# A change to a kernel

A Trainium2 kernel in Tile. Each change is traced through the code before it is run; then its result is given, and at the end why.

## The inputs

From the reference program:

~~~python
D_MODEL = 1024
BATCH = 1
SEQ = 256
DEPTH = 2
CHUNK = 64
Q_BLOCK = 128
N_A_LAYERS = DEPTH // 2
N_B_LAYERS = DEPTH - N_A_LAYERS
DIFF_HEADS = 8
DIFF_HEAD_DIM = D_MODEL // (2 * DIFF_HEADS)
DIFF_V_DIM = 2 * DIFF_HEAD_DIM
SB_HEADS = 16
SB_HEAD_DIM = D_MODEL // SB_HEADS
PEER_HEADS = 8
PEER_N_KEYS = 128
PEER_N_EXPERTS = PEER_N_KEYS * PEER_N_KEYS
PEER_TOPK = 16
PEER_QUERY_DIM = 128
PEER_HALF = PEER_QUERY_DIM // 2
PEER_TOKEN_BLOCK = 128
ROPE_THETA = 10000.0
LN_EPS = 1e-5
RMS_EPS = 1e-5
DEEPNORM_ALPHA = (2.0 * DEPTH) ** 0.25
DEEPNORM_BETA = (8.0 * DEPTH) ** -0.25
DEPTH_2 = 1
N_HEADS = 8
HEAD_DIM = D_MODEL // N_HEADS
ATTN_WIDTH = N_HEADS * HEAD_DIM
ROT_DIM = HEAD_DIM // 4
ROPE_THETA_2 = 500000.0
MOBA_BLOCK = 256
MOBA_TOPK = 3
Q_CHUNK = 32
LRU_WIDTH = D_MODEL
LRU_BLOCKS = 4
LRU_BLOCK_WIDTH = LRU_WIDTH // LRU_BLOCKS
CONV_WIDTH = 4
LRU_C = 8.0
D_FF = 4 * D_MODEL
NORM_EPS = 1e-6
MASK_VALUE = -1e30
_drawn_inputs = setup_inputs
def setup_inputs(seed=0):
    out = dict(first_inputs(seed))
    for name, value in second_inputs(seed + 1).items():
        if name != "x":
            out[name + "_2"] = value
    return out
def setup_inputs(seed=0):
    import zlib
    import numpy as np
    out = dict(_drawn_inputs(seed))
    spreads = {}
    factors = {'subln_g_a': 3.643, 'conv_b_2': 2.686, 'b_rg_a_2': 49.081, 'b_rg_i_2': 23.731}
    for name, (base, spread) in spreads.items():
        noise = np.random.default_rng([zlib.crc32(name.encode()), seed]).standard_normal(out[name].shape)
        drawn = base * np.exp(spread * noise) if base else spread * noise
        out[name] = jnp.asarray(drawn.astype(out[name].dtype))
    for name, factor in factors.items():
        out[name] = (out[name] * factor).astype(out[name].dtype)
    return out
~~~

## The kernel

This version passes the check below. Parts that the changes do not touch are left out, as marked.

~~~python
import math
from contextlib import ExitStack
import numpy as np
import concourse.bass as bass
import concourse.tile as tile
from concourse import mybir
F32 = mybir.dt.float32
F32R = mybir.dt.float32r
F16 = mybir.dt.float16
U16 = mybir.dt.uint16
I32 = mybir.dt.int32
AF = mybir.ActivationFunctionType
ALU = mybir.AluOpType
AX = mybir.AxisListType
P = 128
D = 1024
T = 256
NB = 2
KD = D // P
ALPHA = (2.0 * 2) ** 0.25
NEG = -1e30
LOWEST = -3.4028234663852886e38
GSCALE = 2.0 ** 14
PQ_EVERY = 6
PARTS = 3
DEFER = 6
ROUTE_US = 1.45
GSPLIT = 112
class Stream:
    def __init__(self, nc, raw, parts, srcs, ahead, split_ahead):
        self.nc, self.raw, self.parts, self.srcs = nc, raw, parts, srcs
        self.ahead, self.split_ahead = ahead, split_ahead
        self.loaded, self.cut, self.used = [], [], 0
        self.own = {}
    def load(self, upto):
        while len(self.loaded) < min(upto, len(self.srcs)):
            i = len(self.loaded)
            t = self.raw.tile([P, 1024], F32, tag="raw", name=f"raw{i}")
            self.nc.sync.dma_start(t, self.srcs[i])
            self.loaded.append(t)
    def split(self, upto, oldest):
        while len(self.cut) < min(upto, len(self.srcs)):
            i = len(self.cut)
            if i in self.own:
                pool, n = self.own[i], f"d{i}"
            else:
                if sum(j not in self.own for j in range(oldest, i + 1)) > PARTS:
                    return
                pool, n = self.parts, ""
            self.load(i + 1)
            raw = self.loaded[i]
            hi = pool.tile([P, 1024], F32R, tag="hi" + n, name=f"hi{i}")
            lo = pool.tile([P, 1024], F32R, tag="lo" + n, name=f"lo{i}")
            self.nc.scalar.copy(hi, raw)
            self.nc.vector.tensor_sub(lo, raw, hi)
            self.loaded[i] = None
            self.cut.append((hi, lo))
    def next(self, held=0):
        i = self.used
        self.used += 1
        self.load(i + 1 + self.ahead)
        self.split(i + 1 + self.split_ahead, i - held)
        got = self.cut[i]
        self.cut[i] = None
        return got
    def keep(self, first, count, pool):
        for i in range(self.used + first, self.used + first + count):
            assert i >= len(self.cut)
            self.own[i] = pool
class Background:
    def __init__(self):
        self.live, self.owed, self.taken = [], {}, 0
    def add(self, gen):
        self.live.append(gen)
    def two_banks(self):
        while self.taken == 2:
            yield
        self.taken += 1
    def tick(self, budget=0.0):
        self.taken = 0
        for g in list(self.live):
            spent = self.owed.pop(g, 0.0)
            while spent < budget or budget == 0.0:
                try:
                    cost = next(g)
                except StopIteration:
                    self.live.remove(g)
                    break
                if cost is None or budget == 0.0:
                    spent = budget
                    break
                spent += cost
            if g in self.live:
                self.owed[g] = spent - budget
    def drain(self):
        while self.live:
            self.tick()
class Kernel:
    def __init__(self, tc, ctx, a):
        self.tc, self.ctx, self.a = tc, ctx, a
        self.nc = tc.nc
        self.bg = Background()
        self.const = ctx.enter_context(tc.tile_pool(name="const", bufs=1))
        self.psp = ctx.enter_context(tc.tile_pool(name="psp", bufs=1, space=bass.MemoryType.PSUM))
        self.dram = ctx.enter_context(tc.tile_pool(name="dram", bufs=1, space=bass.MemoryType.DRAM))
        raw = ctx.enter_context(tc.tile_pool(name="raw", bufs=3))
        parts = ctx.enter_context(tc.tile_pool(name="parts", bufs=PARTS))
        self.st = Stream(self.nc, raw, parts, self.plan(), 2, 2)
        self.n = 0
        c = self.const
        self.xh = c.tile([P, KD, T], F32R, tag="xh", name="xh")
        self.xl = c.tile([P, KD, T], F32R, tag="xl", name="xl")
        self.ident = c.tile([P, P], F32, tag="ident", name="ident")
        self.nc.sync.dma_start(self.ident, a["c_ident"])
    def ps(self, tag):
        self.n += 1
        return self.psp.tile([P, 512], F32, tag=tag, name=f"ps_{tag}{self.n}", bufs={"acc": 4, "h": 2, "m": 2}[tag])
    def mm3(self, out, lh, ll, rh, rl, start, stop):
        mm = self.nc.tensor.matmul
        mm(out, lh, rh, start=start, stop=False)
        mm(out, lh, rl, start=False, stop=False)
        mm(out, ll, rh, start=False, stop=stop)
    def part(self, hi, lo, src):
        self.nc.scalar.copy(hi, src)
        self.nc.vector.tensor_sub(lo, src, hi)
    def proj_t(self, xh, xl):
        hi, lo = self.st.next()
        hi = hi.rearrange("p (k n) -> p k n", k=KD)
        lo = lo.rearrange("p (k n) -> p k n", k=KD)
        o = self.ps("h")[:, :T]
        for k in range(KD):
            self.mm3(o, hi[:, k], lo[:, k], xh[:, k], xl[:, k], k == 0, k == KD - 1)
        return o
    def mm_n(self, acc, xh, xl, hi, lo, start, stop):
        mm = self.nc.tensor.matmul
        for x, w, a, b in ((xh, hi, start, False), (xh, lo, False, False), (xl, hi, False, stop)):
            for half in range(2):
                mm(acc[half], x, w[:, half * 512 : half * 512 + 512], start=a, stop=b)
    def proj_n(self, xh, xl, count, pool, ready=None):
        defer = min(DEFER, count - 2)
        self.st.keep(count - defer, defer, pool)
        acc, held = None, []
# ... lines 143 to 146 left out
                acc = [[self.ps("acc") for _ in range(2)] for _ in range(NB)]
# ... lines 148 to 158 left out
        return acc
    def proj_half(self, xh, xl, dst):
        acc = [self.ps("h") for _ in range(NB)]
        mm = self.nc.tensor.matmul
        for j in range(4):
            hi, lo = self.st.next()
            for k in range(2):
                kk = 2 * j + k
                w = slice(k * 512, k * 512 + 512)
                for b in range(NB):
                    t = slice(b * P, b * P + P)
                    self.mm3(acc[b], xh[:, kk, t], xl[:, kk, t], hi[:, w], lo[:, w], kk == 0, kk == KD - 1)
            if j < 3:
                self.bg.tick()
        for b in range(NB):
            self.nc.scalar.copy(dst[:, b], acc[b])
        self.bg.tick()
    def rsqrt(self, pool, out, v, eps, scale=1.0):
        nc = self.nc
        x, y, z = (pool.tile([P, 1], F32, tag=f"rs_{c}", name=f"rs{c}{self.n}") for c in "xyz")
        self.n += 1
        nc.vector.tensor_scalar(x, v, scale, eps, ALU.mult, ALU.add)
        nc.vector.tensor_scalar(y.bitcast(I32), x.bitcast(I32), 1, None, ALU.logical_shift_right)
        nc.vector.tensor_scalar(y.bitcast(I32), y.bitcast(I32), -1.0, 1597463007.0, ALU.mult, ALU.add)
        for i in range(3):
            nc.vector.scalar_tensor_tensor(z, y, y, x, ALU.mult, ALU.mult)
            nc.vector.tensor_scalar(z, z, -0.5, 1.5, ALU.mult, ALU.add)
            nc.vector.tensor_tensor(out if i == 2 else y, y, z, ALU.mult)
    def bcast(self, pool, src, tag):
        t = pool.tile([P, D], F32, tag=tag, name=f"{tag}{self.n}")
        self.n += 1
        self.nc.sync.dma_start(t, src.unsqueeze(0).to_broadcast([P, D]))
        return t
    def gains(self, pool, tag, *srcs):
        t = pool.tile([P, len(srcs), D], F32, tag=tag, name=f"gains{self.n}")
        self.n += 1
        for i, src in enumerate(srcs):
            self.nc.sync.dma_start(t[:, i], src.unsqueeze(0).to_broadcast([P, D]))
        return [t[:, i] for i in range(len(srcs))]
    def transposed(self, b, src):
        for h in range(2):
            ps = self.ps("m")
            for j in range(4):
                k = h * 4 + j
                self.nc.tensor.transpose(ps[:, j * P : j * P + P], src[:, k * P : k * P + P], self.ident)
            v = ps.rearrange("p (k t) -> p k t", k=4)
            sl = (slice(None), slice(h * 4, h * 4 + 4), slice(b * P, b * P + P))
            self.part(self.xh[sl], self.xl[sl], v)
    def ln_stats(self, pool, b, acc, x):
        nc = self.nc
        y = pool.tile([P, D], F32, tag="ln_y", name=f"lny{self.n}", bufs=2)
        st = pool.tile([P, 2, 6], F32, tag="ln_s", name=f"lns{self.n}", bufs=2)
        mv = pool.tile([P, 2], F32, tag="ln_m", name=f"lnm{self.n}", bufs=2)
        r = pool.tile([P, 1], F32, tag="ln_r", name=f"lnr{self.n}", bufs=2)
# ... lines 213 to 220 left out
    def ln_apply(self, out, y, mean, r, g, beta):
        for h in range(2):
            s = slice(h * 512, h * 512 + 512)
            self.nc.vector.scalar_tensor_tensor(y[:, s], y[:, s], mean, g[:, s], ALU.subtract, ALU.mult)
            self.nc.vector.scalar_tensor_tensor(out[:, s], y[:, s], r, beta[:, s], ALU.mult, ALU.add)
    def layer_norm(self, pool, acc, x, g, beta, after=None):
        self.ln_apply(x[:, 0], *self.ln_stats(pool, 0, acc[0], x), g, beta)
        u0 = after(0) if after else x[:, 0]
        s1 = self.ln_stats(pool, 1, acc[1], x)
        self.transposed(0, u0)
        self.ln_apply(x[:, 1], *s1, g, beta)
        self.transposed(1, after(1) if after else x[:, 1])
# ... lines 233 to 246 left out
        for half in range(2):
# ... lines 248 to 252 left out
    def plan_peer(self, layer):
        a, out, n = self.a, [], 0
        for i in range(P):
            if i % PQ_EVERY == 0 and n < 8:
                out.append(a["peer_w_q"][layer * 8 + n])
                n += 1
            out.append(a["peer_u"][layer, i])
        return out + [a["peer_v"][layer, i] for i in range(P)]
    def layer0(self, pool_x):
        nc, tc, a = self.nc, self.tc, self.a
        with ExitStack() as ctx:
            one = ctx.enter_context(tc.tile_pool(name="l0", bufs=1))
            two = ctx.enter_context(tc.tile_pool(name="l0b", bufs=2))
            nc.scalar.preload_act_table_set("natural_log_exp_and_others")
            xt = one.tile([P, KD, T], F32, tag="xt", name="xt0")
            for i in range(4):
                nc.scalar.dma_start(xt[:, 2 * i : 2 * i + 2], a["xT"][:, 2 * i : 2 * i + 2])
                if i == 0:
                    self.st.load(1)
                self.part(self.xh[:, 2 * i : 2 * i + 2], self.xl[:, 2 * i : 2 * i + 2], xt[:, 2 * i : 2 * i + 2])
            self.st.split(2, 0)
            cos = one.tile([P, T], F32, tag="cos", name="cos0")
            sin = one.tile([P, T], F32, tag="sin", name="sin0")
            nc.sync.dma_start(cos, a["c_cos"])
            nc.sync.dma_start(sin, a["c_sin"])
            ones = one.tile([P, P], F32, tag="ones", name="ones0")
            nc.gpsimd.memset(ones, 1.0 / P)
            eps = one.tile([P, 1], F32, tag="eps", name="eps0")
            nc.gpsimd.memset(eps, 1e-5)
            lp = one.tile([P, 4, 64], F32, tag="lp", name="lp0")
            nc.sync.dma_start(lp.rearrange("p a b -> p (a b)"), a["lam"].unsqueeze(0).to_broadcast([P, 256]))
            gcol = one.tile([P, 1], F32, tag="gcol", name="gcol0")
            nc.sync.dma_start(gcol, a["subln"])
            nc.vector.tensor_scalar(gcol, gcol, 0.8, None, ALU.mult)
            lprod = one.tile([P, 2, 64], F32, tag="lprod", name="lprod0")
            ls = one.tile([P, 2], F32, tag="ls", name="ls0")
            lam = one.tile([P, 1], F32, tag="lamc", name="lam0")
            nc.vector.tensor_tensor(lprod, lp[:, 0:4:2], lp[:, 1:4:2], ALU.mult)
            nc.vector.tensor_reduce(ls, lprod, AX.X, ALU.add)
            nc.scalar.activation(ls, ls, AF.Exp)
            nc.vector.tensor_tensor(lam, ls[:, 0:1], ls[:, 1:2], ALU.subtract)
            nc.vector.tensor_scalar(lam, lam, 0.8 - 0.6 * math.exp(0.0), None, ALU.add)
            x = pool_x.tile([P, NB, D], F32, tag="x", name="x0")
            oh = one.tile([P, KD, T], F32R, tag="oh", name="oh0")
            ol = one.tile([P, KD, T], F32R, tag="ol", name="ol0")
            v = one.tile([P, NB, D], F32, tag="v", name="v0")
            halves, past, done = set(), set(), set()
            def rope(ab):
                mc = two.tile([P, 2, T], F32, tag="mc", name=f"mc{self.n}")
                ms = two.tile([P, 2, T], F32, tag="ms", name=f"ms{self.n}")
                r = two.tile([P, 2, T], F32, tag="rr", name=f"rr{self.n}", bufs=4)
                self.n += 1
                nc.gpsimd.tensor_tensor(mc, ab, cos.unsqueeze(1).to_broadcast([P, 2, T]), ALU.mult)
                nc.vector.tensor_tensor(ms, ab, sin.unsqueeze(1).to_broadcast([P, 2, T]), ALU.mult)
                yield
                nc.vector.tensor_tensor(r[:, 0], mc[:, 0], ms[:, 1], ALU.subtract)
                nc.vector.tensor_tensor(r[:, 1], mc[:, 1], ms[:, 0], ALU.add)
                yield r
            def scores(q, k):
                s = [self.ps("acc") for _ in range(4)]
                for qb in range(NB):
                    for ab in range(2):
                        for m in range(4):
                            rows = slice(32 * m, 32 * m + 32)
                            nc.tensor.matmul(
                                s[m][:, P * qb : P * qb + P * (qb + 1)],
                                q[rows, ab, qb * P : qb * P + P],
                                k[rows, ab, : P * (qb + 1)],
                                start=ab == 0,
                                stop=ab == 1,
                                tile_position=(32 * m, 0),
                            )
                return s
            def head(h, s):
                blocks = (slice(0, P), slice(P, 3 * P))
                p = two.tile([P, 2, 3 * P], F32, tag="p", name=f"p{h}", bufs=3)
                aa = two.tile([P, 3, P], F32, tag="aa", name=f"aa{h}", bufs=3)
                mx = two.tile([P, 2, 2], F32, tag="mx", name=f"mx{h}", bufs=4)
                sm = two.tile([P, 2, 2], F32, tag="sm", name=f"sm{h}", bufs=4)
                for m in range(2):
                    late = s[m][:64, 64:448].rearrange("p (a b) -> p a b", b=64)[:, 0:5:4]
                    nc.vector.memset(late, NEG)
                    for qb in range(NB):
                        nc.vector.tensor_reduce(mx[:, qb, m : m + 1], s[m][:, blocks[qb]], AX.X, ALU.max)
                nc.vector.tensor_scalar(mx, mx, -0.125, None, ALU.mult)
                for m in range(2):
                    for qb in range(NB):
# ... lines 340 to 362 left out
                ast = two.tile([P, 3 * P], F32, tag="ast", name=f"ast{h}", bufs=6)
                nc.scalar.copy(ast, at[:, : 3 * P])
                yield
                while h // 4 not in halves:
                    yield
                yield from self.bg.two_banks()
                o = self.ps("m")[:, :T]
                dv = slice(h * P, h * P + P)
                nc.tensor.matmul(o, v[:, 0, dv], ast[:, :T], start=True, stop=False)
                nc.tensor.matmul(o[:, P:T], v[:, 1, dv], ast[:, T:], start=False, stop=True)
                yield
                sq = two.tile([P, T], F32, tag="sq", name=f"sq{h}")
                of = two.tile([P, T], F32, tag="of", name=f"of{h}")
                nc.scalar.activation(sq, o, AF.Square)
                nc.scalar.copy(of, o)
                yield
                yield from self.bg.two_banks()
                ms = self.ps("m")[:, :T]
                nc.tensor.matmul(ms, ones, sq, start=True, stop=True)
                yield
                rs = two.tile([P, T], F32, tag="rs", name=f"rs{h}")
                nc.scalar.activation(rs, ms, AF.Ln, bias=eps)
                nc.scalar.activation(rs, rs, AF.Exp, scale=-0.5)
                nc.vector.scalar_tensor_tensor(of, of, gcol, rs, ALU.mult, ALU.mult)
                yield
                self.part(oh[:, h], ol[:, h], of)
                done.add(h)
            def group(g, qab, kab):
                parts = [rope(qab), rope(kab)]
                for r in parts:
                    next(r)
                yield
                q, k = (next(r) for r in parts)
                yield
                s = scores(q, k)
                self.bg.add(head(2 * g, s[:2]))
                self.bg.add(head(2 * g + 1, s[2:]))
            def qk_group(g):
                qab = two.tile([P, 2, T], F32, tag="qab", name=f"qab{g}")
                kab = two.tile([P, 2, T], F32, tag="kab", name=f"kab{g}")
                for i in range(4):
                    o = self.proj_t(self.xh, self.xl)
                    nc.scalar.copy((qab, kab)[i // 2][:, i % 2], o)
                    self.bg.tick()
                self.bg.add(group(g, qab, kab))
            self.proj_half(self.xh, self.xl, v[:, :, :512])
            halves.add(0)
            nc.sync.dma_start(x, a["x"].rearrange("(b p) d -> p b d", p=P))
            for g in range(4):
                qk_group(g)
            self.proj_half(self.xh, self.xl, v[:, :, 512:])
            halves.add(1)
            gb, bb = self.gains(one, "xt", a["ln_g"][0, 0], a["ln_b"][0, 0])
            acc = self.proj_n(oh, ol, KD, one, lambda k: k in done and len(past) == 8)
            self.layer_norm(two, acc, x, gb, bb)
            return x
    def layer1(self, spill):
        nc, tc, a = self.nc, self.tc, self.a
        mm = nc.tensor.matmul
        with ExitStack() as ctx:
            one = ctx.enter_context(tc.tile_pool(name="l1", bufs=1))
            two = ctx.enter_context(tc.tile_pool(name="l1b", bufs=2))
            nc.scalar.preload_act_table_set("natural_log_exp_and_others")
            W = 3 * P
            mask = one.tile([P, W], F32, tag="mask", name="mask1")
            nc.sync.dma_start(mask, a["c_mask1"])
            tri = one.tile([P, 2, P], F32, tag="tri", name="tri1")
            nc.sync.dma_start(tri, a["c_tri"])
            v = one.tile([P, NB, D], F32, tag="v", name="v1")
            oh = one.tile([P, KD, T], F32R, tag="oh", name="oh1")
            ol = one.tile([P, KD, T], F32R, tag="ol", name="ol1")
            x = one.tile([P, NB, D], F32, tag="x", name="x1")
            halves, past, done = set(), set(), set()
            def head(c, hh, z):
                n = f"1{c}{hh}"
                f32 = lambda t: two.tile([P, W], F32, tag=t, name=t + n)
                zm = two.tile([P, W], F32, tag="zm", name="zm" + n, bufs=4)
                nc.vector.tensor_tensor(zm, z[:, :W], mask, ALU.add)
                e = f32("e")
                nc.scalar.activation(e, zm, AF.Abs)
                nc.scalar.activation(e, e, AF.Exp, scale=-1.0)
                nc.scalar.activation(e, e, AF.Ln, bias=1.0)
                yield
                sp = f32("sp")
                nc.vector.scalar_tensor_tensor(sp, zm, 0.0, e, ALU.max, ALU.add)
                yield
                r = self.ps("acc")
                mm(r[:, :W], tri[:, 0], sp, start=True, stop=False)
                mm(r[:, P : 2 * P], tri[:, 1], sp[:, 2 * P :], start=False, stop=True)
                yield
                w = two.tile([P, W], F32, tag="w", name="w" + n, bufs=10)
                nc.vector.tensor_tensor(w, zm, r[:, :W], ALU.subtract)
                nc.scalar.activation(w, w, AF.Exp)
                past.add((c, hh))
                yield
                while c // 4 not in halves:
                    yield
                yield from self.bg.two_banks()
                o = self.ps("m")[:, :T]
                dv = slice(c * P, c * P + P)
                mm(o, v[:, 0, dv], w[:, :T], start=True, stop=False)
                mm(o[:, P:T], v[:, 1, dv], w[:, T:], start=False, stop=True)
                yield
                rows = slice(64 * hh, 64 * hh + 64)
                self.part(oh[rows, c], ol[rows, c], o[rows])
                done.add((c, hh))
            def chunk(c, k, q):
                zs = [self.ps("acc") for _ in range(2)]
                for hh in range(2):
                    r = slice(64 * hh, 64 * hh + 64)
                    mm(zs[hh][:, :T], k[r, :P], q[r], start=True, stop=True, tile_position=(64 * hh, 0))
                for hh in range(2):
                    r = slice(64 * hh, 64 * hh + 64)
                    mm(zs[hh][:, T:W], k[r, P:], q[r, P:], start=True, stop=True, tile_position=(64 * hh, 0))
                for hh in range(2):
                    self.bg.add(head(c, hh, zs[hh]))
# ... lines 479 to 481 left out
            for c in range(KD):
                k, q = (two.tile([P, T], F32, tag=t, name=f"{t}1{c}") for t in "kq")
# ... lines 484 to 495 left out
    def peer(self, layer, spill, begin):
        nc, tc, a = self.nc, self.tc, self.a
        mm = nc.tensor.matmul
        H = self.dram.tile([P, P, T], F32, tag="H", name=f"H{layer}", bufs=1)
        gctx = ExitStack()
        lctx = ExitStack()
        parts = ((gctx, GSPLIT, P), (lctx, 0, GSPLIT))
        G = []
        for c, first, end in parts:
            gp = c.enter_context(tc.tile_pool(name=f"g{layer}{first}", bufs=1, side="right"))
            G.append((gp.tile([P, end - first, T], F32, tag="G", name=f"G{layer}{first}"), first, end))
        with ExitStack() as ctx:
            one = ctx.enter_context(tc.tile_pool(name=f"u1{layer}", bufs=1))
            two = ctx.enter_context(tc.tile_pool(name=f"u2{layer}", bufs=2))
            iota4 = one.tile([P, P, 4], F16, tag="iota4", name=f"iota4{layer}")
            iotak = one.tile([P, 16, 8], F16, tag="iotak", name=f"iotak{layer}")
            nc.sync.dma_start(iota4, a["c_iota4"])
            nc.sync.dma_start(iotak, a["c_iotak"])
            IX = [one.tile([P, 2, 16, 8], U16, tag=f"ix{b}", name=f"ix{layer}{b}") for b in range(NB)]
            PO = [one.tile([P, 16, 8], U16, tag=f"po{b}", name=f"po{layer}{b}") for b in range(NB)]
            GS = [one.tile([P, 16, 8], F32, tag=f"gs{b}", name=f"gs{layer}{b}") for b in range(NB)]
            IDT = [one.tile([P, T], F16, tag=f"idt{c}", name=f"idt{layer}{c}") for c in range(2)]
            GH = one.tile([P, T], F16, tag="gh", name=f"gh{layer}")
            GL = one.tile([P, T], F16, tag="gl", name=f"gl{layer}")
            ready = {}
            def top16(vals, idx, src, w):
                nc.vector.max(vals[:, :8], src)
                nc.vector.max_index(idx[0], vals[:, :8], src)
                nc.vector.match_replace(w, vals[:, :8], src, LOWEST)
                nc.vector.max(vals[:, 8:], w)
                nc.vector.max_index(idx[1], vals[:, 8:], w)
            def routing():
                for h in range(8):
# ... lines 529 to 531 left out
                    sc = [self.ps("acc") for _ in range(2)]
# ... lines 533 to 538 left out
                    for b in range(NB):
                        vt = one.tile([P, 2, 16], F32, tag="vt", name=f"vt{layer}{h}{b}")
                        scr = one.tile([P, 512], F32, tag="scr", name=f"scr{layer}{h}{b}")
# ... lines 542 to 551 left out
                        gs = one.tile([P, 16], F32, tag="gs16", name=f"gs16{layer}{h}{b}")
# ... lines 553 to 560 left out
                for b in range(NB):
                    gm = one.tile([P, 1, 8], F32, tag="gm", name=f"gm{layer}{b}")
# ... lines 563 to 568 left out
                for b in range(NB):
                    sm = one.tile([P, 8], F32, tag="gsum", name=f"gsum{layer}{b}")
# ... lines 571 to 574 left out
                    for c in range(2):
                        pu = one.tile([P, 16, 8], U16, tag="pu", name=f"pu{layer}{b}{c}")
                        pf = one.tile([P, 16, 8], F16, tag="pf", name=f"pf{layer}{b}{c}")
                        xf = one.tile([P, 16, 8], F16, tag="xf", name=f"xf{layer}{b}{c}")
# ... lines 579 to 584 left out
                        idf = one.tile([P, 16, 8], F32, tag=f"idf{c}", name=f"idf{layer}{b}{c}")
                        yield 0.5
                        for k in (0, 8):
                            e = one.tile([P, 8, 16, 8], F16, tag="scr", name=f"e{layer}{b}{c}{k}")
# ... lines 589 to 612 left out
                    gsc = one.tile([P, P], F32, tag="gsc", name=f"gsc{layer}{b}")
# ... lines 614 to 618 left out
                for q in range(T // 4 + 2):
                    if q < T // 4:
                        t = slice(4 * q, 4 * q + 4)
                        oh1 = one.tile([P, P, 4], F16, tag="oh1", name=f"oh1{layer}{q}")
                        oh[q] = two.tile([P, 3, P, 4], F16, tag="oh3", name=f"oh3{layer}{q}", bufs=3)
# ... lines 624 to 630 left out
                        ps = self.ps("acc")
# ... lines 632 to 645 left out
            def store(i):
                if i in hs:
                    nc.sync.dma_start(H[:, 2 * i : 2 * i + 2], hs.pop(i))
            n = 0
            for i in range(P):
                if i % PQ_EVERY == 0 and n < 8:
                    o = self.proj_t(self.xh, self.xl)
                    qt = two.tile([P, T], F32, tag="qt", name=f"qt{layer}{n}")
                    sk = two.tile([P, P], F32, tag="sk", name=f"sk{layer}{n}")
# ... lines 655 to 660 left out
                if i % 2 == 0:
                    hs[i // 2] = two.tile([P, 2, T], F32, tag="hs", name=f"hs{layer}{i}")
# ... lines 663 to 668 left out
        with ExitStack() as ctx:
            two = ctx.enter_context(tc.tile_pool(name=f"v2{layer}", bufs=4, reuse_waits="tile"))
# ... lines 671 to 673 left out
            def weigh():
                i = len(wl)
                while len(hl) < min(i // 2 + 3, P // 2):
                    hl.append(two.tile([P, 2, T], F32, tag="hl", name=f"hl{layer}{len(hl)}"))
                    nc.sync.dma_start(hl[-1], H[:, 2 * len(hl) - 2 : 2 * len(hl)])
                w = two.tile([P, T], F32, tag="wf", name=f"wf{layer}{i}", bufs=2)
                pool, n = (two, "") if i < last else (lp, str(i))
                wh, wo = (pool.tile([P, T], F32R, tag=t + n, name=f"{t}{layer}{i}") for t in ("wh", "wo"))
                g, first, _ = G[0 if i >= GSPLIT else 1]
                nc.vector.tensor_tensor(w, g[:, i - first], hl[i // 2][:, i % 2], ALU.mult)
                wl.append((wh, wo))
                return wh, wo, w
            for i in range(2):
                self.part(*weigh())
            acc = [[self.ps("acc") for _ in range(2)] for _ in range(NB)]
            held = []
            for i in range(P):
                if i == GSPLIT:
                    lctx.close()
                    lp = lctx.enter_context(tc.tile_pool(name=f"ln{layer}", bufs=1, side="right", reuse_waits="tile"))
                    self.st.keep(last - i, DEFER, lp)
                    xr = lp.tile([P, NB, D], F32, tag="xr", name=f"xr{layer}")
# ... lines 696 to 716 left out
    def mean_square(self, pool, out, halves, eps, tag):
        nc = self.nc
        junk = pool.tile([P, 512], F32, tag="ms_j", name=f"msj{tag}", bufs=2)
        ss = pool.tile([P, 2], F32, tag="ms_s", name=f"mss{tag}", bufs=2)
        for h in range(2):
            nc.scalar.activation(junk, halves[h], AF.Square, accum_out=ss[:, h : h + 1])
        nc.vector.tensor_tensor(ss[:, 0:1], ss[:, 0:1], ss[:, 1:2], ALU.add)
        self.rsqrt(pool, out, ss[:, 0:1], eps, 1.0 / D)
    def pre_norm(self, pool, b, x, gain, tag):
        r = pool.tile([P, 1], F32, tag="pn_r", name=f"pnr{tag}{b}", bufs=2)
        u = pool.tile([P, D], F32, tag="pn_u", name=f"pnu{tag}{b}", bufs=2)
        self.mean_square(pool, r, (x[:, :512], x[:, 512:]), 1e-6, f"p{tag}{b}")
        for h in range(2):
            s = slice(h * 512, h * 512 + 512)
            self.nc.vector.scalar_tensor_tensor(u[:, s], x[:, s], r, gain[:, s], ALU.mult, ALU.mult)
        return u
    def post_norm(self, pool, b, acc, x, gain, tag):
        r = pool.tile([P, 1], F32, tag="qn_r", name=f"qnr{tag}{b}", bufs=2)
        u = pool.tile([P, D], F32, tag="qn_u", name=f"qnu{tag}{b}", bufs=2)
        self.mean_square(pool, r, acc, 1e-6, f"q{tag}{b}")
        for h in range(2):
            s = slice(h * 512, h * 512 + 512)
            self.nc.vector.scalar_tensor_tensor(u[:, s], acc[h], r, gain[:, s], ALU.mult, ALU.mult)
            self.nc.vector.tensor_tensor(x[:, s], x[:, s], u[:, s], ALU.add)
    def softplus_neg(self, pool, out, lam):
        nc = self.nc
        e, y, y2, acc = (pool.tile([P, KD], F32, tag=f"sp_{c}", name=f"sp_{c}") for c in ("e", "y", "y2", "a"))
# ... lines 744 to 756 left out
    def block2(self, spill):
# ... lines 758 to 760 left out
        keep = outer.enter_context(tc.tile_pool(name="b2o", bufs=1))
        with ExitStack() as ctx:
            one = ctx.enter_context(tc.tile_pool(name="b2", bufs=1))
            two = ctx.enter_context(tc.tile_pool(name="b2b", bufs=2))
            W = 3 * P
            mask = one.tile([P, W], F32, tag="mask", name="mask2")
            nc.sync.dma_start(mask, a["c_mask2"])
            cos = one.tile([P, NB, 16], F32, tag="cos", name="cos2")
            sin = one.tile([P, NB, 16], F32, tag="sin", name="sin2")
            nc.sync.dma_start(cos, a["c_cos2"])
            nc.sync.dma_start(sin, a["c_sin2"])
            cv = one.tile([P, KD, 8], F32, tag="cv", name="cv2")
            nc.sync.dma_start(cv, a["cols2"])
            nc.scalar.preload_act_table(AF.Exp)
            decay = one.tile([P, KD], F32, tag="decay", name="decay2")
            lam = one.tile([P, KD], F32, tag="lam", name="lam2")
# ... lines 777 to 779 left out
            qk = [one.tile([P, NB, D], F32, tag=t, name=t) for t in ("qn", "kn")]
            v = keep.tile([P, NB, D], F32, tag="vh", name="v2")
            ah = one.tile([P, KD, T], F32R, tag="ah", name="ah2")
            al = one.tile([P, KD, T], F32R, tag="al", name="al2")
            def rope(t, half):
                for b in range(NB):
                    z = t[:, b, half * 512 : half * 512 + 512].rearrange("p (h d) -> p h d", h=4)
                    x1, x2 = z[:, :, :16], z[:, :, 16:32]
                    c, s = (y[:, b : b + 1].to_broadcast([P, 4, 16]) for y in (cos, sin))
                    m = [one.tile([P, 4, 16], F32, tag=f"rm{j}", name=f"rm{j}{self.n}{b}") for j in range(4)]
                    for o, (i, j) in zip(m, ((x1, c), (x2, s), (x2, c), (x1, s))):
                        nc.vector.tensor_tensor(o, i, j, ALU.mult)
                    nc.vector.tensor_tensor(x1, m[0], m[1], ALU.subtract)
                    nc.vector.tensor_tensor(x2, m[2], m[3], ALU.add)
                self.n += 1
            blocks = (slice(0, P), slice(P, W))
            finished = set()
            def head(h):
                n = f"2{h}"
                d = slice(h * P, h * P + P)
                yield from self.bg.two_banks()
                pt = self.ps("m")
                for i in range(2):
                    for b in range(NB):
                        c = (2 * i + b) * P
                        nc.tensor.transpose(pt[:, c : c + P], qk[i][:, b, d], self.ident)
                yield
                th = two.tile([P, 2, T], F32, tag="th", name="th" + n)
                nc.scalar.copy(th.rearrange("p a b -> p (a b)"), pt)
                yield
                s = self.ps("acc")
                for qb in range(NB):
                    q, k = slice(qb * P, qb * P + P), slice(0, (qb + 1) * P)
                    mm(s[:, blocks[qb]], th[:, 0, q], th[:, 1, k], start=True, stop=True)
                yield
                sm = two.tile([P, W], F32, tag="sm", name="sm" + n)
                p = two.tile([P, W], F32, tag="p", name="p" + n)
                mx = two.tile([P, 2], F32, tag="mx", name="mx" + n)
                su = two.tile([P, 2], F32, tag="su", name="su" + n)
                nc.vector.tensor_tensor(sm, s[:, :W], mask, ALU.add)
                scale = P ** -0.5
                for qb in range(NB):
                    nc.vector.tensor_reduce(mx[:, qb : qb + 1], sm[:, blocks[qb]], AX.X, ALU.max)
                nc.vector.tensor_scalar(mx, mx, -scale, None, ALU.mult)
                for qb in range(NB):
                    nc.scalar.activation(
                        p[:, blocks[qb]], sm[:, blocks[qb]], AF.Exp, bias=mx[:, qb : qb + 1], scale=scale, accum_out=su[:, qb : qb + 1]
                    )
                yield
                nc.vector.reciprocal(su, su)
                for qb in range(NB):
                    nc.vector.tensor_scalar(p[:, blocks[qb]], p[:, blocks[qb]], su[:, qb : qb + 1], None, ALU.mult)
                yield
                yield from self.bg.two_banks()
                at = self.ps("m")
                for i in range(3):
                    c = slice(i * P, i * P + P)
                    nc.tensor.transpose(at[:, c], p[:, c], self.ident)
                yield
                pt = two.tile([P, W], F32, tag="pt", name="pt" + n, bufs=9)
                nc.scalar.copy(pt, at[:, :W])
                yield
                while not loaded:
                    yield
                yield from self.bg.two_banks()
                o = self.ps("m")[:, :T]
                mm(o, v[:, 0, d], pt[:, :T], start=True, stop=False)
                mm(o[:, P:T], v[:, 1, d], pt[:, T:], start=False, stop=True)
                yield
                self.part(ah[:, h], al[:, h], o)
                finished.add(h)
            def heads(first):
                for h in range(first, first + 4):
                    self.bg.add(head(h))
                    yield
                    yield
# ... lines 856 to 864 left out
            xc = one.tile([P, KD, T], F32, tag="xc", name="xc2")
            rr = one.tile([P, KD, T], F32, tag="rr", name="rr2")
            ii = one.tile([P, KD, T], F32, tag="ii", name="ii2")
            gg = one.tile([P, KD, T], F32, tag="gg", name="gg2")
            ga = one.tile([P, KD, T], F32, tag="ga", name="ga2")
            gl = one.tile([P, KD, T], F32, tag="gl", name="gl2")
            ya = one.tile([P, KD, T], F32, tag="ya", name="ya2")
            for half in range(2):
                ch = one.tile([P, 4, T], F32R, tag="ch", name=f"ch{half}")
                cl = one.tile([P, 4, T], F32R, tag="cl", name=f"cl{half}")
                for j in range(4):
                    c = half * 4 + j
                    o = self.proj_t(self.xh, self.xl)
                    xp = two.tile([P, T + 3], F32, tag="xp", name=f"xp{c}")
# ... lines 879 to 904 left out
            def lru():
# ... lines 906 to 913 left out
                aa = [two.tile([P, T], F32, tag="aa", name=f"aa{c}", bufs=KD) for c in range(KD)]
                for c in range(KD):
# ... lines 916 to 918 left out
                    m = two.tile([P, T], F32, tag="m2", name=f"m2{c}")
# ... lines 920 to 935 left out
            lh = one.tile([P, KD, T], F32R, tag="qn", name="lh2")
            ll = one.tile([P, KD, T], F32R, tag="kn", name="ll2")
# ... lines 938 to 949 left out
            mh = keep.tile([P, KD, T], F32R, tag="vh", name="mh2")
            ml = keep.tile([P, KD, T], F32R, tag="vl", name="ml2")
# ... lines 952 to 956 left out
        with tc.tile_pool(name="b2n", bufs=1, reuse_waits="tile") as two:
            x = two.tile([P, NB, D], F32, tag="x", name="x2")
# ... lines 959 to 968 left out
        with ExitStack() as ctx:
            one = ctx.enter_context(tc.tile_pool(name="mlp", bufs=1))
            two = ctx.enter_context(tc.tile_pool(name="mlpb", bufs=2))
            F = 32
            uh = one.tile([P, F, T], F32R, tag="uh", name="uh2")
            ul = one.tile([P, F, T], F32R, tag="ul", name="ul2")
            x = one.tile([P, NB, D], F32, tag="x", name="x3")
            nc.sync.dma_start(x, spill)
            gain = self.bcast(one, a["mlp_post_norm_2"][0], "gain")
            for c in range(F):
                r = two.tile([P, T], F32, tag="r", name=f"r{c}")
# ... lines 980 to 986 left out
def body(tc, a, stop="all"):
    nc = tc.nc
    with ExitStack() as ctx:
        ctx.enter_context(tc.manual_schedule())
        k = Kernel(tc, ctx, a)
        with tc.tile_pool(name="xa", bufs=1) as px:
# ... lines 993 to 996 left out
            spill = k.dram.tile([P, NB, D], F32, tag="xs", name="xs")
# ... lines 998 to 1006 left out
        def begin(pool):
            (pre,) = k.gains(pool, "pre", a["attn_pre_norm_2"][0])
            return lambda x: lambda b: k.pre_norm(pool, b, x[:, b], pre, "b")
# ... lines 1010 to 1014 left out
def layout(i):
    f = np.float32
    r = {}
    x = i["x"][0]
    r["x"] = x
    r["xT"] = np.ascontiguousarray(x.T.reshape(KD, P, T).transpose(1, 0, 2))
    def cols(w):
        return np.ascontiguousarray(w.reshape(KD, P, -1, P).transpose(2, 1, 0, 3)).reshape(-1, P, KD * P)
    def rows(w):
        return np.ascontiguousarray(w.reshape(-1, P, D))
    def halves(w):
        return np.ascontiguousarray(w.reshape(4, 2, P, 2, 512).transpose(3, 0, 2, 1, 4)).reshape(8, P, D)
    w = i["w_qkv_a"][0]
    order = []
    for g in range(4):
        for base in (0, D):
            for half in range(2):
                order += [base + (4 * g + m) * 64 + half * 32 + d for m in range(4) for d in range(32)]
    r["w_qk0"] = cols(w[:, np.array(order)])
    r["w_v0"] = halves(w[:, 2 * D :])
    r["w_o0"] = rows(i["w_o_a"][0])
    r["lam"] = i["lambda_qk_a"][0].reshape(-1)
    r["subln"] = i["subln_g_a"][0].reshape(P, 1)
    r["ln_g"], r["ln_b"] = i["ln_g"], i["ln_b"]
    pos = np.arange(T, dtype=f)
    inv = (f(10000.0) ** (-np.arange(0, 64, 2, dtype=f) / f(64))).astype(f)
    ang = (pos[:, None] * inv[None, :]).astype(f)
    r["c_cos"] = np.ascontiguousarray(np.tile(np.cos(ang).T, (4, 1))).astype(f)
    r["c_sin"] = np.ascontiguousarray(np.tile(np.sin(ang).T, (4, 1))).astype(f)
    r["c_ident"] = np.eye(P, dtype=f)
    r["c_iota4"] = np.tile(np.repeat(np.arange(P), 4).reshape(1, P, 4), (P, 1, 1)).astype(np.float16)
    r["c_iotak"] = np.tile(np.repeat(np.arange(16), 8).reshape(1, 16, 8), (P, 1, 1)).astype(np.float16)
    w = i["w_kv_b"]
    r["w_k1"] = cols(w[:, :D])
    r["w_v1"] = halves(w[:, D:])
    r["w_q1"] = cols(i["w_q_b"][0])
    r["w_o1"] = rows(i["w_o_b"][0])
    k, q = np.arange(P)[:, None], np.arange(P)[None, :]
    strict = np.where(k < q, 0.0, NEG).astype(f)
    r["c_mask1"] = np.concatenate([strict, np.zeros((P, P), f), strict], 1)
    r["c_tri"] = np.stack([(k >= q).astype(f), np.ones((P, P), f)], 1)
    w = i["w_in_2"][0]
    q2, k2, v2 = (halves(w[:, j * D : (j + 1) * D]) for j in range(3))
# ... lines 1058 to 1072 left out
    ang = (pos[:, None] * inv[None, :]).astype(f).reshape(NB, P, 16).transpose(1, 0, 2)
# ... lines 1074 to 1079 left out
def kernel(**inputs):
    import concourse.bacc as bacc
    from concourse.bass_utils import run_bass_kernel_spmd
    nc = bacc.Bacc("TRN2", target_bir_lowering=False, num_devices=1)
    arrays = {k: np.ascontiguousarray(v) for k, v in layout({k: np.asarray(v) for k, v in inputs.items()}).items()}
    a = {k: nc.dram_tensor(k, v.shape, mybir.dt.from_np(v.dtype), kind="ExternalInput").ap() for k, v in arrays.items()}
    a["out"] = nc.dram_tensor("out", (T, D), F32, kind="ExternalOutput").ap()
    with tile.TileContext(nc) as tc:
        body(tc, a)
    r = run_bass_kernel_spmd(nc, [arrays], core_ids=[0])
    return r.results[0]["out"].reshape(1, T, D)
~~~

## The check

Each version is built for the chip and then run in the instruction-level simulator with its race detector on. The run must end, and the outputs must be finite and agree with the reference within bounds. A version can fail by a data race, a semaphore race, a deadlock, NaN or inf, wrong values, a read of memory that it has not written, or a refusal by the build. The simulator fills memory that was never written with NaN and refuses most reads of bytes that still belong to an earlier tile. Tile gives a tile its slot at its first write; tiles of one tag take their slots in the order in which the code first writes them, while other ready work may be reordered; a deadlock over slots is found when the kernel is built.

## Change 1, to the kernel above

~~~diff
--- before.py
+++ after.py
@@ -267,10 +267,13 @@
             xt = one.tile([P, KD, T], F32, tag="xt", name="xt0")
             for i in range(4):
                 nc.scalar.dma_start(xt[:, 2 * i : 2 * i + 2], a["xT"][:, 2 * i : 2 * i + 2])
-                if i == 0:
-                    self.st.load(1)
-                self.part(self.xh[:, 2 * i : 2 * i + 2], self.xl[:, 2 * i : 2 * i + 2], xt[:, 2 * i : 2 * i + 2])
-            self.st.split(2, 0)
+                if i < 2:
+                    self.st.load(i + 1)
+            for i in range(4):
+                sl = (slice(None), slice(2 * i, 2 * i + 2))
+                self.part(self.xh[sl], self.xl[sl], xt[sl])
+                if i < 2:
+                    self.st.split(i + 1, 0)
             cos = one.tile([P, T], F32, tag="cos", name="cos0")
             sin = one.tile([P, T], F32, tag="sin", name="sin0")
             nc.sync.dma_start(cos, a["c_cos"])
@@ -297,31 +300,31 @@
             ol = one.tile([P, KD, T], F32R, tag="ol", name="ol0")
             v = one.tile([P, NB, D], F32, tag="v", name="v0")
             halves, past, done = set(), set(), set()
-            def rope(ab):
-                mc = two.tile([P, 2, T], F32, tag="mc", name=f"mc{self.n}")
-                ms = two.tile([P, 2, T], F32, tag="ms", name=f"ms{self.n}")
-                r = two.tile([P, 2, T], F32, tag="rr", name=f"rr{self.n}", bufs=4)
-                self.n += 1
-                nc.gpsimd.tensor_tensor(mc, ab, cos.unsqueeze(1).to_broadcast([P, 2, T]), ALU.mult)
-                nc.vector.tensor_tensor(ms, ab, sin.unsqueeze(1).to_broadcast([P, 2, T]), ALU.mult)
-                yield
-                nc.vector.tensor_tensor(r[:, 0], mc[:, 0], ms[:, 1], ALU.subtract)
-                nc.vector.tensor_tensor(r[:, 1], mc[:, 1], ms[:, 0], ALU.add)
+            def rope(o, n):
+                sw = two.tile([P, T], F32, tag="sw", name=f"sw{n}")
+                mc = two.tile([P, T], F32, tag="mc", name=f"mc{n}")
+                r = two.tile([P, T], F32, tag="rr", name=f"rr{n}", bufs=4)
+                for q in range(4):
+                    to, src = slice(32 * q, 32 * q + 32), slice(32 * (q ^ 1), 32 * (q ^ 1) + 32)
+                    nc.scalar.copy(sw[to], o[src])
+                nc.vector.tensor_tensor(mc, o, cos, ALU.mult)
+                nc.gpsimd.tensor_tensor(sw, sw, sin, ALU.mult)
+                yield
+                nc.vector.tensor_tensor(r, mc, sw, ALU.add)
                 yield r
             def scores(q, k):
-                s = [self.ps("acc") for _ in range(4)]
+                s = [self.ps("acc") for _ in range(2)]
                 for qb in range(NB):
-                    for ab in range(2):
-                        for m in range(4):
-                            rows = slice(32 * m, 32 * m + 32)
-                            nc.tensor.matmul(
-                                s[m][:, P * qb : P * qb + P * (qb + 1)],
-                                q[rows, ab, qb * P : qb * P + P],
-                                k[rows, ab, : P * (qb + 1)],
-                                start=ab == 0,
-                                stop=ab == 1,
-                                tile_position=(32 * m, 0),
-                            )
+                    for m in range(2):
+                        rows = slice(64 * m, 64 * m + 64)
+                        nc.tensor.matmul(
+                            s[m][:, P * qb : P * qb + P * (qb + 1)],
+                            q[rows, qb * P : qb * P + P],
+                            k[rows, : P * (qb + 1)],
+                            start=True,
+                            stop=True,
+                            tile_position=(64 * m, 0),
+                        )
                 return s
             def head(h, s):
                 blocks = (slice(0, P), slice(P, 3 * P))
@@ -387,29 +390,22 @@
                 yield
                 self.part(oh[:, h], ol[:, h], of)
                 done.add(h)
-            def group(g, qab, kab):
-                parts = [rope(qab), rope(kab)]
-                for r in parts:
-                    next(r)
-                yield
+            def chunk(h, parts):
                 q, k = (next(r) for r in parts)
                 yield
-                s = scores(q, k)
-                self.bg.add(head(2 * g, s[:2]))
-                self.bg.add(head(2 * g + 1, s[2:]))
-            def qk_group(g):
-                qab = two.tile([P, 2, T], F32, tag="qab", name=f"qab{g}")
-                kab = two.tile([P, 2, T], F32, tag="kab", name=f"kab{g}")
-                for i in range(4):
-                    o = self.proj_t(self.xh, self.xl)
-                    nc.scalar.copy((qab, kab)[i // 2][:, i % 2], o)
+                self.bg.add(head(h, scores(q, k)))
+            def qk_head(h):
+                parts = []
+                for i in "qk":
+                    parts.append(rope(self.proj_t(self.xh, self.xl), f"{i}0{h}"))
+                    next(parts[-1])
                     self.bg.tick()
-                self.bg.add(group(g, qab, kab))
+                self.bg.add(chunk(h, parts))
             self.proj_half(self.xh, self.xl, v[:, :, :512])
             halves.add(0)
             nc.sync.dma_start(x, a["x"].rearrange("(b p) d -> p b d", p=P))
-            for g in range(4):
-                qk_group(g)
+            for h in range(KD):
+                qk_head(h)
             self.proj_half(self.xh, self.xl, v[:, :, 512:])
             halves.add(1)
             gb, bb = self.gains(one, "xt", a["ln_g"][0, 0], a["ln_b"][0, 0])
@@ -1025,12 +1021,7 @@
     def halves(w):
         return np.ascontiguousarray(w.reshape(4, 2, P, 2, 512).transpose(3, 0, 2, 1, 4)).reshape(8, P, D)
     w = i["w_qkv_a"][0]
-    order = []
-    for g in range(4):
-        for base in (0, D):
-            for half in range(2):
-                order += [base + (4 * g + m) * 64 + half * 32 + d for m in range(4) for d in range(32)]
-    r["w_qk0"] = cols(w[:, np.array(order)])
+    r["w_qk0"] = cols(w[:, : 2 * D].reshape(D, 2, KD, P).transpose(0, 2, 1, 3).reshape(D, 2 * D))
     r["w_v0"] = halves(w[:, 2 * D :])
     r["w_o0"] = rows(i["w_o_a"][0])
     r["lam"] = i["lambda_qk_a"][0].reshape(-1)
@@ -1040,7 +1031,7 @@
     inv = (f(10000.0) ** (-np.arange(0, 64, 2, dtype=f) / f(64))).astype(f)
     ang = (pos[:, None] * inv[None, :]).astype(f)
     r["c_cos"] = np.ascontiguousarray(np.tile(np.cos(ang).T, (4, 1))).astype(f)
-    r["c_sin"] = np.ascontiguousarray(np.tile(np.sin(ang).T, (4, 1))).astype(f)
+    r["c_sin"] = np.ascontiguousarray(np.concatenate([-np.sin(ang).T, np.sin(ang).T] * 2)).astype(f)
     r["c_ident"] = np.eye(P, dtype=f)
     r["c_iota4"] = np.tile(np.repeat(np.arange(P), 4).reshape(1, P, 4), (P, 1, 1)).astype(np.float16)
     r["c_iotak"] = np.tile(np.repeat(np.arange(16), 8).reshape(1, 16, 8), (P, 1, 1)).astype(np.float16)
~~~

### Trace

1. The diff, hunk by hunk.
 - `layer0` start: all four `xT` DMAs are issued first, with `self.st.load(1)` and `load(2)` among them. Then come four `part` calls on `xh`/`xl`, with `split(1, 0)` and `split(2, 0)` between them.
 - `rope`: takes a PSUM "h" tile `o`. It writes `sw` and `mc` ([P, T], two slots each) and `rr` ([P, T], four slots). Tags `ms`, `qab`, `kab` go.
 - `scores`: two "acc" banks instead of four, 64-row tiles, one matmul per block.
 - `group`/`qk_group` become `chunk`/`qk_head`. The first phase of `rope` now runs right after each projection.
 - The loop runs over eight heads instead of four groups.
 - `layout`: new column order in `w_qk0`, signed `c_sin`.

2. Start-up hunk. `load(1)` and `load(2)` write raw0 and raw1 out of three slots. `split(1, 0)` cuts i=0, where the sum is 1. `split(2, 0)` cuts i=1, where the sum is 2, against PARTS = 3. The later `next()` for i=0 loads up to 3 and splits up to 3, where the sum for i=2 is 3 and is allowed. Slices 0:2, 2:4, 4:6 and 6:8 of `xh` are all written before `proj_half`. This hunk holds.

3. Weight order. `w[:, :2*D]` reshaped to (D, 2, 8, 128) and transposed by (0, 2, 1, 3) gives q0, k0, q1, k1, up to k7: sixteen blocks of 128 columns, the same count as before. `qk_head` consumes them as "q" then "k". `plan` is left out, so its iteration order cannot be read, but the count and shape it sees are unchanged. Block q_h holds sub-heads 2h and 2h+1, 64 columns each. Old `head(2*g)` took m = 0, 1 of group g, which are sub-heads 4g and 4g+1, so the head numbering agrees.

4. Rotation. For q=0 `sw[0:32]` takes `o[32:64]`; for q=1 it takes `o[0:32]`; q=2 and q=3 swap 64:96 with 96:128. `c_sin` rows are -sin, sin, -sin, sin. Rows 0:32 therefore give x1·cos − x2·sin, and rows 32:64 give x2·cos + x1·sin. Old code computed the same two results. The concatenation has 128 rows.

5. Operand legality. The ScalarE copies read PSUM and write SBUF, 32 partitions from quadrant starts. `mc` is a VectorE multiply with one PSUM input (`o`) and one SBUF input (`cos`). GpSimd gets `sw` and `sin`, both in SBUF, so the rule that it cannot touch PSUM is kept. ScalarE and VectorE both read the bank of `o`; the Trainium skill says such reads collide in one bank × quadrant even when both are reads, and Tile orders two engines on one bank of a tensor. No race comes from this.

6. Scores. qb=0 writes columns 0:128, qb=1 writes 128:384. Each output is one complete product over 64 rows with `start=True, stop=True`. The second start clears written-bits, not the data of columns 0:128, as the PSUM page of the Trainium skill states. m=0 and m=1 are different row tiles in different "acc" banks. The `late` memset in `head` covers columns already written (up to 384). Values hold.

7. Slots of `mc` and `sw`, by hand. Question: is a third tile of either tag written before the first is released?
 - `qk_head(0)`, "q": `proj_t`, then `next(parts[-1])` emits the `sw` copies, `nc.vector.tensor_tensor(mc, o, cos, ALU.mult)` and the GpSimd multiply. mc_q0 takes slot 0. The generator stops at its first `yield`, before `nc.vector.tensor_tensor(r, mc, sw, ALU.add)`.
 - `qk_head(0)`, "k": mc_k0 takes slot 1. `self.bg.tick()` runs, but `chunk(0)` is not yet in `live`. It is added only after the loop, by `self.bg.add(chunk(h, parts))`.
 - `qk_head(1)`, "q": `next(parts[-1])` emits the multiply into mc_q1, the third tile of a tag with two slots. Only afterwards does `self.bg.tick()` run `chunk(0)`, whose `q, k = (next(r) for r in parts)` emits the adds that last read mc_q0 and mc_k0.
 The peak is three live tiles in two slots, for `mc` and for `sw`.

8. Does anything close it? VectorE receives, in written order: multiply mc_q0, multiply mc_k0, multiply mc_q1, add r_q0, add r_k0. The third multiply needs the slot of mc_q0, freed only by add r_q0, which stands behind it on the same engine. ScalarE is caught too: the copies into sw_q1 need sw_q0 released by that same add. A scheduler free to move ready work could lift add r_q0 ahead, since its inputs and an `rr` slot are ready. But `body` enters `tc.manual_schedule()`, which reads as keeping written order per engine. `Stream.split` supports that reading, as it returns early when more than PARTS parts would be live in code order. If per-engine order holds, this is a cycle on VectorE.

9. Comparison with the removed code. Old `group` emitted both first phases and, at its next turn, both adds. The next group's `rope` came four projections later. At most two `mc` and two `ms` were live, which fitted two slots. The removed `qab`/`kab` buffers carried the longer wait. The new middle trip repeats the fault: at h=4 "q", mc_q4 is written before `chunk(3)` reads mc_q3. At h=7 it is the same.

10. Is `m` a counterexample showing that early reuse is harmless? An "m" bank may be taken by a PE matmul before another head's ScalarE evacuation is written. There the blocked engine (PE) is not the releasing one (ScalarE), and as long as the evacuation does not stand behind work that waits for the blocked matmul, in-order queues still advance. With `mc` the blocked and releasing engine are the same, so that case gives no cover.

11. Remaining places. `rr` has four slots. r_q0 and r_k0 are read by `scores` at the following turn of `chunk(0)`, before r_q2 is written, so it fits. "acc" needs two banks per head out of four; its release inside `head` is partly left out, so it is not guessed at. "h" has two banks, and both readers of `o` are written at once after the projection. SBUF use falls.

12. Weighing. Arithmetic, layout, PSUM flags and operand rules hold on the printed lines. The one fault found is the third `mc`/`sw` tile ahead of the add that frees the first. It is met in `qk_head(1)`, and is certain if manual scheduling keeps each engine's written order. The remaining doubt is whether ready work may overtake under `manual_schedule`. The forecast is a deadlock over slots, probably found by the build.

Verdict before the run: it deadlocks (chance of passing: 30 in 100).

### Result

The version deadlocked.

~~~text
DeadlockException: Deadlock detected!
Tile swq01_323 (needed by I-326, InstTensorCopy from kernel.py::309) is waiting for a slot of tag 'sw' of pool 'l0b' (bufs=2); all of that tag's slots are held by swk00_283, swq00_243.
Tile raw12_489 (needed by I-490, InstDMACopy from kernel.py::39) is waiting for a slot of tag 'raw' of pool 'raw' (bufs=3); all of that tag's slots are held by raw10_380, raw11_437, raw9_334.
If the tiles on a line above must be live at the same time, raise bufs= for their tag or give some of them another tag.
  line 1078, in kernel: with tile.TileContext(nc) as tc:
~~~

## Trying a fix

Steps 7 and 8 found this: swq01 needs a slot held by swq00 and swk00, bufs=2. The raw12 line, held by raw9, raw10 and raw11, follows: raw9's ScalarE copy stands behind swq01's. Three slots suffice. `sq` and `of` have the same slip after `halves.add(1)`.

~~~diff
--- before.py
+++ after.py
@@ -302,6 +302,6 @@
             halves, past, done = set(), set(), set()
             def rope(o, n):
-                sw = two.tile([P, T], F32, tag="sw", name=f"sw{n}")
-                mc = two.tile([P, T], F32, tag="mc", name=f"mc{n}")
+                sw = two.tile([P, T], F32, tag="sw", name=f"sw{n}", bufs=3)
+                mc = two.tile([P, T], F32, tag="mc", name=f"mc{n}", bufs=3)
                 r = two.tile([P, T], F32, tag="rr", name=f"rr{n}", bufs=4)
                 for q in range(4):
@@ -375,6 +375,6 @@
                 nc.tensor.matmul(o[:, P:T], v[:, 1, dv], ast[:, T:], start=False, stop=True)
                 yield
-                sq = two.tile([P, T], F32, tag="sq", name=f"sq{h}")
-                of = two.tile([P, T], F32, tag="of", name=f"of{h}")
+                sq = two.tile([P, T], F32, tag="sq", name=f"sq{h}", bufs=4)
+                of = two.tile([P, T], F32, tag="of", name=f"of{h}", bufs=4)
                 nc.scalar.activation(sq, o, AF.Square)
                 nc.scalar.copy(of, o)
~~~

The third `sw` and `mc` tiles get free slots; the adds of `chunk(0)` are then written before the fourth. Heads 4 to 7 likely resume close together after `halves.add(1)`, so four `sq` and `of` slots cover all of them. The changed tags take 14 KiB against 24 KiB per partition for the removed ones and the two originals, besides the old `sq` and `of`. The left-out lines of `head` and `proj_n` keep some doubt about `acc` and `m` banks. Chance of passing: 80 in 100.

The patched version passed the check.

The run confirms that three `sw` and three `mc` slots are enough and that no deadlock remains; the patched version was not run on a chip. The patch cures the fault for the check and gives up no part of the change, only 6 KiB per partition. The 14 KiB in the try leaves out the new `rr`, 4 KiB, while the 24 KiB counts the old one; with `rr`, `sq` and `of` on both sides it is 18 KiB against 28 KiB. The cause says `sq` and `of` "have the same slip": that is a guess, since it depends on left-out lines of `head`, and no run tested those slots alone.

## Why change 1 failed

A tile written in a generator's first phase keeps its slot until the second phase reads it. If that read stands behind a write that waits for the slot, on an engine kept in written order, neither can proceed. The rule comes from the slot message and from `rope`, whose only release of `sw` and `mc` is the add after its `yield`.

Before the change the projections were copied into `qab` and `kab`, and `group` ran both phases of one group before the next group's `rope` began.

On a chip. The build stops while the instructions are being ordered, so no program exists and nothing reaches a chip.

The trace in hindsight. Steps 7 and 8 decided it, and both hold: the third `sw`/`mc` tile is written before `chunk(0)` is ticked, and the peak is three live tiles in two slots.

Step 8 leads with `mc` on VectorE, while the message names `sw` at I-326; the step covers that too with "ScalarE is caught too". The `raw` line was not foreseen.

Step 8 rested on a guess that `manual_schedule()` keeps written order. The result fits that: the add was not lifted ahead. Step 11 left the "acc" release in `head` open because lines are left out; the patched version has the same two-bank `scores` and passed. Step 11 did not count `sq` and `of`, whose slots the patched version also raises; whether two would have been enough is not shown.

To carry over. When a generator's first phase is moved ahead of the point where its second phase is queued, count in written order how many tiles of each tag are written before the instruction that last reads the oldest, and compare that with `bufs`. Under a manual schedule, also check whether that reader sits behind the blocked write or its dependents on an in-order engine.
